# Transformer block with differential attention, gated linear attention and product-key experts

A Trainium2 kernel in Tile, and a series of changes to it. Each change is traced through the code, then its result is given.

Weight blocks of [128, 1024] stream through `Stream`: a DMA on the sync queue fills `wraw`, ScalarE rounds it into `whi`, and Vector or GpSimd forms the remainder `wlo`, each tag with three slots in `W`. `product` multiplies these blocks by split activations in three matmuls per contraction tile and hands the PSUM result to a callback, which `W.later` defers to the next `W.next()` or `W.flush()`. Attention, gating and routing work runs as generators in `Jobs`, ticked between matmuls. The last phase holds sixteen [128, 256] sums as halves of eight PSUM banks over 128 expert tiles, then scales them, adds `x2` and stores. The framework derives semaphores and slot releases from the tiles' accesses, and PSUM accesses are ordered by bank within a tile.

## The kernel

This version passes the check below. Parts that the changes do not touch are left out, as marked.

~~~python
from contextlib import ExitStack
import concourse.bass as bass
import concourse.tile as tile
from concourse import mybir
from concourse._compat import with_exitstack
F32 = mybir.dt.float32
F32R = mybir.dt.float32r
U32 = mybir.dt.uint32
AF = mybir.ActivationFunctionType
OP = mybir.AluOpType
AX = mybir.AxisListType
PSUM = bass.MemoryType.PSUM
DRAM = bass.MemoryType.DRAM
D = 2048
T = 256
KT = 16
EPS = 1e-6
FMAX = 3.0e38
NGA = 8
NADA1, NADA2 = 28, 51
G0, G1 = 14, 46
C_ID, C_IOTA, C_SEL, C_END0 = 0, 128, 256, 258
# ... lines 23 to 26 left out
class Stream:
    def __init__(self, nc, pool, blocks, nraw, nsplit, look, on_pool=(), whole=()):
        self.nc, self.pool, self.blocks, self.on_pool, self.whole = nc, pool, blocks, on_pool, whole
        self.nraw, self.nsplit, self.look = nraw, nsplit, look
        self.raw, self.parts = {}, {}
        self.i = self.d = self.s = 0
        self.pend = []
    def later(self, f):
        self.pend.append(f)
    def flush(self):
        while self.pend:
            self.pend.pop(0)()
    def load_to(self, n):
        while self.d < min(n, len(self.blocks)):
            r = self.pool.tile([128, 1024], F32, name="wraw", bufs=self.nraw)
            self.nc.sync.dma_start(r, self.blocks[self.d])
            self.raw[self.d] = r
            self.d += 1
    def split_to(self, n):
        nc = self.nc
        while self.s < min(n, len(self.blocks)):
            self.load_to(self.s + self.nraw)
            r = self.raw.pop(self.s)
            if self.s in self.whole:
                self.parts[self.s] = (r, None)
                self.s += 1
                continue
            hi = self.pool.tile([128, 1024], F32R, name="whi", bufs=self.nsplit)
            lo = self.pool.tile([128, 1024], F32R, name="wlo", bufs=self.nsplit)
            nc.scalar.activation(hi, r, AF.Copy)
            e = nc.gpsimd if self.s in self.on_pool else nc.vector
            e.tensor_tensor(lo, r, hi.bitcast(F32), OP.subtract)
            self.parts[self.s] = (hi, lo)
            self.s += 1
        self.load_to(self.s + self.nraw)
    def next(self):
        self.split_to(self.i + self.look)
        p = self.parts.pop(self.i)
        self.i += 1
        self.flush()
        return p
class Jobs:
    def __init__(self):
        self.lanes = {}
    def add(self, lane, gen, wait=1):
        self.lanes.setdefault(lane, []).append([wait, gen])
    def tick(self, n=1):
        for lane in list(self.lanes.values()):
            if lane:
                j = lane[0]
                j[0] -= n
                if j[0] <= 0:
                    try:
                        j[0] = next(j[1]) or 1
                    except StopIteration:
                        lane.pop(0)
    def limit(self, lane, n):
        while len(self.lanes.get(lane, ())) > n:
            self.tick()
    def drain(self):
        while any(self.lanes.values()):
            self.tick()
@with_exitstack
def block_kernel(ctx, tc, a, out):
    nc = tc.nc
    ctx.enter_context(tc.manual_schedule())
    V, S, G, PE = nc.vector, nc.scalar, nc.gpsimd, nc.tensor
    cst = ctx.enter_context(tc.tile_pool(name="cst", bufs=1))
    wpool = ctx.enter_context(tc.tile_pool(name="wpool", bufs=1))
    dram = ctx.enter_context(tc.tile_pool(name="dram", bufs=1, space=DRAM))
    wa, br = (lambda i: [a["w_a"][2 * i], a["w_a"][2 * i + 1]]), (lambda i: [a["w_br"][i]])
    blocks, on_pool = [], set()
    for i in range(49 + NGA):
        if i == 0 or (i < 25 and i % 3 != 0) or (25 <= i < 49 and (i - 25) % 6 < 3):
            on_pool |= {len(blocks) + 1} if i < 25 and i % 3 == 1 else {len(blocks), len(blocks) + 1}
        blocks += wa(i)
    for m in range(16):
        if m + NGA < 16:
            blocks += wa(49 + m + NGA)
        on_pool |= {len(blocks), len(blocks) + 2}
        blocks += br(2 * m) + wa(65 + m) + br(2 * m + 1)
    blocks += [a["w_o"][i] for i in range(32)]
    on_pool |= set(range(len(blocks), len(blocks) + 32 + 2 * G0))
    blocks += ([a["w_q"][i] for i in (0, 2, 1, *range(3, 32))] + [a["u"][i] for i in range(256)]
               + [a["v"][i, :, q * 1024:(q + 1) * 1024] for i in range(128) for q in range(2)])
    W = Stream(nc, wpool, blocks, 3, 3, 2, on_pool)
    jobs = Jobs()
    ccols = cst.tile([128, 2, KT], F32)
    nc.sync.dma_start(ccols, a["ccols"])
    K0 = cst.tile([128, C_END0], F32)
    ident = K0[:, C_ID:C_ID + 128]
    eps = cst.tile([128, 1], F32)
    V.memset(eps, EPS)
    one = cst.tile([128, 1], F32)
    V.memset(one, 1.0)
    def rsqrt(pool, v, shape, name, ytag=None, ttag=None):
        y = pool.tile(shape, F32, name=name + "y", tag=ytag or name + "y", bufs=1)
        t = pool.tile(shape, F32, name=name + "t", tag=ttag or name + "t", bufs=1)
        S.activation(t, v, AF.Ln, bias=eps[:, 0:1])
        S.activation(y, t, AF.Exp, scale=-0.5)
        V.scalar_tensor_tensor(t, v, EPS, y, op0=OP.add, op1=OP.mult)
        V.scalar_tensor_tensor(t, t, -0.5, y, op0=OP.mult, op1=OP.mult)
        V.scalar_tensor_tensor(y, t, 1.5, y, op0=OP.add, op1=OP.mult)
        return y
    def explog():
        S.preload_act_table_set("natural_log_exp_and_others")
    def split(hi, lo, x):
        S.activation(hi, x, AF.Copy)
        V.tensor_tensor(lo, x, hi.bitcast(F32), OP.subtract)
    nlam = cst.tile([128, 1], F32)
    mid = ExitStack()
    hpool = mid.enter_context(tc.tile_pool(name="hpool", bufs=1))
    H = hpool.tile([128, 2, KT, 512], F32R)
    scd = dram.tile([16, 128], F32)
    P = hpool.tile([128, P_END], F32)
    gcols = hpool.tile([128, 64], F32)
    gpart = hpool.tile([128, 64, 2], F32)
    pst = ExitStack()
    ps = pst.enter_context(tc.tile_pool(name="ps1", bufs=1, space=PSUM))
    def sp(name):
        return ps.tile([128, 512], F32, name="sp", bufs=5)
    with ExitStack() as st:
        p0 = st.enter_context(tc.tile_pool(name="p0", bufs=1))
        whole = {i for i in range(64) if i % 8 in (2, 5)}
        crow = p0.tile([16, 128], F32, name="crow", tag="sq", bufs=2)
        nc.scalar.dma_start(crow, a["c_row"])
        A = Stream(nc, p0, [a["ada1"][i] for i in range(64)], 5, 4, 3, (), whole)
# ... lines 154 to 156 left out
        gs1 = p0.tile([128, KT, 2], F32)
        ada1 = p0.tile([128, 32, 2], F32)
        o2048 = p0.tile([128, 128], F32)
        G.memset(o2048, 1.0 / 2048)
        xs = p0.tile([128, KT, 512], F32)
        sc = p0.tile([128, 2, KT], F32)
        cm = p0.tile([128, KT, 128], F32R)
        G.memset(cm.bitcast(F32), 0.0)
        cf = p0.tile([128, KT, 4], F32)
# ... lines 166 to 177 left out
        tot = p0.tile([128, 512], F32)
        def cols_job(g):
            r = rows.pop(g)
            for j in range(4):
                PE.matmul(acols[:, 4 * g + j, :], r[0:4, j * 128:(j + 1) * 128],
                          K0[0:4, C_SEL:C_SEL + 2], start=True, stop=True)
            yield 1
            c = slice(4 * g, 4 * g + 4)
            V.tensor_tensor(ada1[:, c], acols[:, c],
                            P[:, P_ADAB:P_ADAB + 32][:, c, None].to_broadcast([128, 4, 2]), OP.add)
            if g >= 4:
                k0 = 4 * g - 16
                V.scalar_tensor_tensor(gs1[:, k0:k0 + 4], ada1[:, c], 1.0,
                                       P[:, P_N1 + k0:P_N1 + k0 + 4][:, :, None].to_broadcast([128, 4, 2]),
                                       op0=OP.add, op1=OP.mult)
                jobs.add("h", h_job(k0), 1)
        def h_job(k0):
            while normed[0] < k0 + 4:
                yield 1
# ... lines 197 to 208 left out
        def norm_job():
# ... lines 210 to 214 left out
            for k in range(KT):
                if k == 0:
                    S.activation(tot, xs[:, 0], AF.Square)
                else:
                    sq = p0.tile([128, 512], F32, name="sq", bufs=2)
# ... lines 220 to 225 left out
            yield 2
            for k in range(0, KT, 2):
                G.tensor_tensor(xs[:, k:k + 2], xs[:, k:k + 2],
                                rstd[:, None, :].to_broadcast([128, 2, 512]), OP.mult)
                normed[0] = k + 2
                yield 1
        def lam_job():
            lamv = p0.tile([128, 4, 64], F32, name="lamv", tag="sq", bufs=2)
            nc.sync.dma_start(lamv, a["lam"][None].to_broadcast([128, 4, 64]))
            yield 4
            lsum = p0.tile([128, 2], F32)
            for i in range(2):
                V.scalar_tensor_tensor(lamv[:, 2 * i], lamv[:, 2 * i], 1.0, lamv[:, 2 * i + 1],
                                       op0=OP.mult, op1=OP.mult, accum_out=lsum[:, i:i + 1])
            S.activation(lsum, lsum, AF.Exp)
            V.tensor_tensor(nlam, lsum[:, 1:2], lsum[:, 0:1], OP.subtract)
            V.tensor_scalar(nlam, nlam, -0.2, None, op0=OP.add)
            yield
        jobs.add("norm", norm_job(), 1)
        jobs.add("norm", lam_job(), 1)
        for g in (0, 4, 1, 5, 2, 6, 3, 7):
            acc = ps.tile([128, 512], F32, name="acc", bufs=3)
            for q in range(8):
                hi, lo = A.next()
                for j in range(2):
                    k = q * 2 + j
                    c = slice(j * 512, (j + 1) * 512)
                    if lo is None:
                        PE.matmul(acc[0:4], cf[:, k], hi[:, c], start=False, stop=(k == KT - 1))
                    else:
                        PE.matmul(acc, cm[:, k], hi[:, c], start=(k == 0), stop=False)
                        PE.matmul(acc, cm[:, k], lo[:, c], start=False, stop=(k == KT - 1))
                jobs.tick()
            rows[g] = p0.tile([4, 512], F32, name="rows", bufs=1)
            S.activation(rows[g], acc[0:4], AF.Copy)
            jobs.add("cols", cols_job(g), 1)
        W.load_to(3)
        jobs.drain()
    yst = ExitStack()
    ypool = yst.enter_context(tc.tile_pool(name="ypool", bufs=1))
    o256 = ypool.tile([128, 128], F32)
    V.memset(o256, 1.0 / 256)
    YA = ypool.tile([128, 2, 8, 256], F32R)
    glr = ypool.tile([32, 512], F32)
    in2 = ExitStack()
    handoff = yst.enter_context(tc.tile_pool(name="handoff", bufs=1))
    ade = []
    def ada2_job(apool, i0, i1, wait):
        for q in range(2):
            cb = apool.tile([128, 1024], F32, name="cb")
            nc.sync.dma_start(cb, scd.rearrange("a b -> (a b)")[None, q * 1024:(q + 1) * 1024].to_broadcast([128, 1024]))
            for i in range(i0, i1):
                r = apool.tile([128, 1024], F32, name="a2", bufs=3)
                nc.sync.dma_start(r, a["ada2"][i, :, q * 1024:(q + 1) * 1024])
                ade.append((cb, i, q, r))
                if len(ade) > 2:
                    ada2_sum(*ade.pop(0))
                yield wait[i % len(wait)]
            while ade:
                ada2_sum(*ade.pop(0))
                yield 1
        c = slice(i0, i1)
        V.tensor_tensor(gcols[:, c], gpart[:, c, 0], gpart[:, c, 1], OP.add)
        V.tensor_tensor(gcols[:, c], gcols[:, c], P[:, P_ADAB + 32:P_ADAB + 96][:, c], OP.add)
    def ada2_sum(cb, i, q, r):
        V.scalar_tensor_tensor(r, r, 1.0, cb, op0=OP.mult, op1=OP.mult, accum_out=gpart[:, i, q:q + 1])
    def product(c0, n, out_, rhs=None, nk=KT):
        acc = ps.tile([128, 512], F32, name="acc", bufs=3)
        for k in range(nk):
            if k % 8 == 0:
                hi, lo = W.next()
            h = hi[:, (k % 8) * 128:(k % 8) * 128 + 128]
            l = lo[:, (k % 8) * 128:(k % 8) * 128 + 128]
            src = H if rhs is None else rhs
            mh, ml = src[:, 0, k, c0:c0 + n], src[:, 1, k, c0:c0 + n]
            PE.matmul(acc[:, :n], h, mh, start=(k == 0), stop=False)
            PE.matmul(acc[:, :n], h, ml, start=False, stop=False)
            PE.matmul(acc[:, :n], l, mh, start=False, stop=(k == nk - 1))
            if (k + 1) % (1024 // n) == 0:
                jobs.tick()
        W.later(lambda: out_(acc))
    def da_values(pool, vt, vh, vl):
        p = sp("vt")
        for b in range(4):
            PE.transpose(p[:, b * 128:(b + 1) * 128], vt[:, b * 128:(b + 1) * 128], ident)
        yield 1
        S.activation(vh, p, AF.Copy)
        yield 1
        V.tensor_tensor(vl, p, vh.bitcast(F32), OP.subtract)
        yield
    def newton(t, v, y):
        V.scalar_tensor_tensor(t, v, EPS, y, op0=OP.add, op1=OP.mult)
        V.scalar_tensor_tensor(t, t, -0.5, y, op0=OP.mult, op1=OP.mult)
        V.scalar_tensor_tensor(y, t, 1.5, y, op0=OP.add, op1=OP.mult)
    def da_head(pool, j, tq, sq, sk, vh, vl):
# ... lines 321 to 327 left out
        rk = pool.tile([128, 512], F32, name="rk", tag="sk", bufs=2)
        tk_ = pool.tile([128, 512], F32, name="rkt", tag="sw", bufs=1)
        rq = pool.tile([128, 4], F32, name="rq", bufs=2)
        tq_ = pool.tile([128, 4], F32, name="rqt", bufs=2)
# ... lines 332 to 340 left out
        sw = pool.tile([128, 2, 256], F32, name="sw", bufs=1)
# ... lines 342 to 348 left out
        mx = pool.tile([128, 4], F32, name="mx", bufs=2)
        z = pool.tile([128, 4], F32, name="z", bufs=2)
        r = pool.tile([128, 4], F32, name="r", bufs=2)
        ah = pool.tile([128, 4, 256], F32R, name="ah", bufs=1)
        al = pool.tile([128, 4, 256], F32R, name="al", bufs=1)
        sc, pt = {}, {}
        def scores(b):
            for m in range(2):
                s = sc[b, m] = sp("s")
                PE.matmul(s, tq[m * 64:m * 64 + 64, 512 + b * 128:640 + b * 128],
                          tq[m * 64:m * 64 + 64, 0:512], start=True, stop=True)
        def maxima(b):
            for m in range(2):
                V.reduce_max(mx[:, 2 * b + m:2 * b + m + 1], sc[b, m], axis=AX.X)
            c = slice(2 * b, 2 * b + 2)
            V.scalar_tensor_tensor(mx[:, c], mx[:, c], -1.0, rq[:, c], op0=OP.mult, op1=OP.mult)
        def exps(b):
            pt[b] = pool.tile([128, 2, 512], F32, name="pt", bufs=2)
            for m in range(2):
                i = 2 * b + m
                S.activation(pt[b][:, m], sc[b, m], AF.Exp, bias=mx[:, i:i + 1], scale=rq[:, i:i + 1],
                             accum_out=z[:, i:i + 1])
        def combine(b):
            c, p = 2 * b, pt[b]
            V.reciprocal(r[:, c:c + 2], z[:, c:c + 2])
            V.tensor_tensor(r[:, c + 1:c + 2], r[:, c + 1:c + 2], nlam, OP.mult)
            V.tensor_scalar(p[:, 0], p[:, 0], r[:, c:c + 1], None, op0=OP.mult)
            V.scalar_tensor_tensor(p[:, 0], p[:, 1], r[:, c + 1:c + 2], p[:, 0], op0=OP.mult, op1=OP.add)
        def turn(b):
            p = sp("at")
            for k in range(4):
                PE.transpose(p[:, k * 128:(k + 1) * 128], pt[b][:, 0, k * 128:(k + 1) * 128], ident)
            return p.rearrange("p (k q) -> p k q", k=4)
# ... lines 382 to 407 left out
    def da_out(pool, j, ah, al, vh, vl):
# ... lines 409 to 415 left out
        so = pool.tile([128, 256], F32, name="so", bufs=1)
        S.activation(so, o, AF.Square)
        og = pool.tile([128, 256], F32, name="og", bufs=1)
# ... lines 419 to 423 left out
        y = pool.tile([128, 256], F32, name="oy", bufs=1)
        t = pool.tile([128, 256], F32, name="ot", bufs=1)
        v = pool.tile([128, 256], F32, name="ov", tag="so", bufs=1)
# ... lines 427 to 440 left out
    def da_units(pool, j):
        t = {}
        def v_out(acc):
            vt = ev.tile([128, 512], F32, name="vt", bufs=2)
            S.activation(vt, acc, AF.Copy)
            jobs.limit("db", 0)
            t["vh"] = pool.tile([128, 512], F32R, name="vh", bufs=2)
            t["vl"] = pool.tile([128, 512], F32R, name="vl", bufs=2)
            jobs.add("dv", da_values(pool, vt, t["vh"], t["vl"]), 1)
        def k_out(acc):
            jobs.limit("da", 1)
            t["tq"] = pool.tile([128, 768], F32, name="tq", bufs=2)
            t["sk"] = pool.tile([128, 512], F32, name="sk", bufs=2)
            S.activation(t["sk"], acc, AF.Square)
            S.activation(t["tq"][:, 0:512], acc, AF.Copy, scale=P[:, P_KG:P_KG + 1])
        def q_out(acc):
            t["sq"] = pool.tile([128, 256], F32, name="sq", bufs=2)
            S.activation(t["sq"], acc[:, 0:256], AF.Square)
            S.activation(t["tq"][:, 512:768], acc[:, 0:256], AF.Copy, scale=P[:, P_QG:P_QG + 1])
            jobs.add("da", da_head(pool, j, t["tq"], t["sq"], t["sk"], t["vh"], t["vl"]), 1)
# ... lines 461 to 463 left out
    def gla_head(pool, h, kt, qt, vts, gr):
        def big(name, tag):
            return pool.tile([128, 512], F32, name=name, tag=tag, bufs=2)
        vn = pool.tile([128, 4, 256], F32, name="vn", bufs=1)
        bcol = [P[:, c + h:c + h + 1] for c in (P_BF, P_BB)]
        z, e, la, bt, pv = {}, {}, {}, {}, {}
        def values(u):
            pv[u] = sp("vn")
            for b in range(4):
                PE.transpose(pv[u][:, b * 128:(b + 1) * 128], vts[u][:, b * 128:(b + 1) * 128], ident)
        def values_copy(u):
            S.activation(vn[:, :, u * 128:(u + 1) * 128], pv[u].rearrange("p (b v) -> p b v", b=4), AF.Copy)
        def gate_in(d):
            z[d] = sp("z")
            PE.matmul(z[d], w2[:, d, h * 128:(h + 1) * 128], glr, start=True, stop=True)
        def gate_exp(d):
            e[d] = big("e", "X")
            S.activation(e[d], z[d], AF.Abs, bias=bcol[d])
            S.activation(e[d], e[d], AF.Exp, scale=-1.0)
        def gate_min(d):
            la[d] = big("la", "Y")
            V.tensor_scalar(la[d], z[d], bcol[d], 0.0, op0=OP.add, op1=OP.min)
        def gate_ln(d):
            S.activation(e[d], e[d], AF.Ln, bias=one[:, 0:1])
        def gate_sum(d):
            V.tensor_tensor(la[d], la[d], e[d], OP.subtract)
            bt[d] = pool.tile([128, 512], F32, name="bt", bufs=2)
            r = slice(None, None, 1 if d == 0 else -1)
            V.tensor_tensor_scan(bt[d][:, r], KG[:, C_SMF:C_SMF + 512], la[d][:, r], 0.0, op0=OP.mult, op1=OP.add)
        qi, ki, ks, dec = {}, {}, {}, {}
        def decays(d):
            b3 = bt[d].rearrange("p (c t) -> p c t", c=8)
            last = b3[:, :, 63:64] if d == 0 else b3[:, :, 0:1]
            qi[d] = pool.tile([128, 256], F32, name="q_in", bufs=2)
            ki[d] = pool.tile([128, 256], F32, name="k_in", bufs=2)
            dec[d] = pool.tile([128, 8], F32, name="de", bufs=2)
            ks[d] = big("k_st", "X")
            S.activation(qi[d], bt[d][:, 256:512], AF.Exp, scale=1.0 / 16)
            S.activation(ki[d], bt[d][:, 256:512], AF.Exp, scale=-1.0 / 16)
            S.activation(dec[d][:, :, None], last, AF.Exp, scale=1.0 / 16)
            V.tensor_tensor(ks[d].rearrange("p (c t) -> p c t", c=8), last.to_broadcast([128, 8, 64]), b3,
                            OP.subtract)
        def state_exp(d):
            S.activation(ks[d], ks[d], AF.Exp, scale=1.0 / 16)
            V.tensor_tensor(qi[d], qi[d], qt, OP.mult)
            V.tensor_tensor(ki[d], ki[d], kt[:, 256:512], OP.mult)
        def state_in(d):
            V.tensor_tensor(ks[d], ks[d], kt, OP.mult)
        am = pool.tile([128, 2, 2, 128], F32, name="am", bufs=1)
        att = {}
        def inner(d):
            if d == 0:
                att[0] = sp("att").rearrange("p (d b i) -> p d b i", d=2, b=2)
            for b in range(2):
                c = slice(b * 128, (b + 1) * 128)
                PE.matmul(att[0][:, d, b], ki[d][:, c], qi[d][:, c], start=True, stop=True)
        def inner_mask():
            for d in range(2):
                m = KG[:, (C_MF, C_MB)[d]:(C_MF, C_MB)[d] + 128].bitcast(U32)
                V.copy_predicated(am[:, d], m[:, None, :].to_broadcast([128, 2, 128]), att[0][:, d])
            V.tensor_tensor(am[:, 0], am[:, 0], am[:, 1], OP.add)
        kn, pk = {}, {}
        def turn(d):
            pk[d] = sp("kn")
            for b in range(4):
                c = slice(b * 128, (b + 1) * 128)
                PE.transpose(pk[d][:, c], ks[d][:, c], ident)
        def turn_copy(d):
            kn[d] = big("kn", "Y")
            S.activation(kn[d], pk[d], AF.Copy)
        order = {0: list(range(8)), 1: [3, 2, 1, 0, 7, 6, 5, 4]}
        states, cur, pst_ = {0: {}, 1: {}}, {}, {}
        def state_mm(d, i0):
            p = pst_[d, i0] = [sp("st") for _ in range(2)]
            for i in range(i0, min(i0 + 4, 7)):
                b, r = divmod(order[d][i], 2)
                PE.matmul(p[r][:, b % 2 * 256:b % 2 * 256 + 256], kn[d][r * 64:r * 64 + 64, b * 128:(b + 1) * 128],
                          vn[r * 64:r * 64 + 64, b], start=True, stop=True)
        def state_up(d, i0, n):
            for i in range(i0, i0 + n):
# ... lines 544 to 549 left out
                new = pool.tile([128, 256], F32, name="S", bufs=10)
# ... lines 551 to 638 left out
        y = pool.tile([128, 256], F32, name="gry", tag="k_in", bufs=2)
        t = pool.tile([128, 256], F32, name="grt", tag="k_in", bufs=2)
# ... lines 641 to 651 left out
    def gla_units(h, start):
        t = {"v": []}
        def k_out(acc):
            t["k"] = ev.tile([128, 512], F32, name="kt", bufs=2)
            S.activation(t["k"], acc, AF.Copy)
        def v_out(acc):
            vt = ev.tile([128, 512], F32, name="vt", bufs=2)
            S.activation(vt, acc, AF.Copy)
            t["v"].append(vt)
        def q_out(acc):
            t["q"] = ev.tile([128, 256], F32, name="qt", bufs=2)
            S.activation(t["q"], acc[:, 0:256], AF.Copy, scale=128.0 ** -0.5)
            t["r"] = ev.tile([128, 2, 256], F32, name="gr", bufs=2)
        def r_out(u, acc):
            S.activation(t["r"][:, u], acc[:, 0:256], AF.Copy)
            if u:
                S.activation(t["r"], t["r"], AF.Silu)
                explog()
                start(h, t["k"], t["q"], t["v"], t["r"])
# ... lines 671 to 673 left out
        product(256, 256, q_out)
        product(256, 256, lambda acc: r_out(0, acc))
        product(256, 256, lambda acc: r_out(1, acc))
    explog()
    with tc.tile_pool(name="dapool", bufs=1) as pool:
        K = pool.tile([128, C_END], F32)
        nc.sync.dma_start(K, a["consts"])
        o128 = pool.tile([128, 128], F32)
        V.memset(o128, 1.0 / 128)
        sub8 = pool.tile([128, 1], F32)
        V.tensor_scalar(sub8, P[:, P_SUB:P_SUB + 1], 0.8, None, op0=OP.mult)
        jobs.add("ada", ada2_job(pool, 0, NADA1, (3,)), 1)
        product(0, 512, lambda acc: S.activation(glr, acc[0:32], AF.Copy))
        for j in range(8):
            da_units(pool, j)
        held = []
        gla_units(0, lambda *t: held.append(t))
        W.flush()
        jobs.drain()
    ypool2 = yst.enter_context(tc.tile_pool(name="ypool2", bufs=1))
    YB = ypool2.tile([128, 2, 8, 256], F32R)
    gpool = in2.enter_context(tc.tile_pool(name="gpool", bufs=1))
    KG = gpool.tile([128, C_END2], F32)
    nc.sync.dma_start(KG, a["consts2"])
    w2 = gpool.tile([32, 2, 512], F32)
    V.memset(w2, 0.0)
    nc.sync.dma_start(w2[0:16, 0, :], a["w2f"])
    nc.sync.dma_start(w2[16:32, 1, :], a["w2b"])
    def gla_start(*t):
        jobs.limit("gla", 0)
        jobs.add("gla", gla_head(gpool, *t))
    ag = ExitStack()
    apool = ag.enter_context(tc.tile_pool(name="apool", bufs=1, side="right"))
    jobs.add("ada", ada2_job(apool, NADA1, NADA2, (2,)), 1)
    gla_start(*held[0])
    for h in range(1, 4):
        gla_units(h, gla_start)
    jobs.limit("ada", 0)
    ag.close()
    gapool = yst.enter_context(tc.tile_pool(name="gapool", bufs=1, side="right"))
    GA = {}
    def gate(m):
        def out_(acc):
            GA[m] = gapool.tile([128, 256], F32, name="ga", bufs=NGA + 2)
            S.activation(GA[m], acc[:, 0:256], AF.Copy)
        product(256, 256, out_)
    for m in range(NGA):
        gate(m)
    jobs.drain()
    in2.close()
    ap2 = ExitStack()
    jobs.add("ada", ada2_job(ap2.enter_context(tc.tile_pool(name="apool2", bufs=1)), NADA2, 64, (5,)))
    with tc.tile_pool(name="mpool", bufs=1) as pool:
        for m in range(16):
# ... lines 728 to 730 left out
            def a_out(acc, m=m, t=t):
                ga = GA.pop(m)
                S.activation(ga, ga, AF.Sigmoid)
                t["z"] = pool.tile([128, 256], F32, name="zt", bufs=2)
                V.tensor_tensor(t["z"], acc[:, 0:256], ga, OP.mult)
            def g_out(acc, t=t):
                t["g"] = pool.tile([128, 256], F32, name="gb", bufs=2)
                S.activation(t["g"], acc[:, 0:256], AF.Sigmoid)
            def b_out(acc, m=m, t=t):
                V.tensor_tensor(t["g"], acc[:, 0:256], t["g"], OP.mult)
                V.tensor_tensor(t["z"], t["z"], t["g"], OP.add)
                split(H[:, 0, m, 0:256], H[:, 1, m, 0:256], t["z"])
            product(0, 256, a_out, YA, 8)
            product(256, 256, g_out)
            product(0, 256, b_out, YB, 8)
        W.flush()
        jobs.drain()
    ap2.close()
    yst.close()
    x2d = dram.tile([128, KT, T], F32)
    tab = ctx.enter_context(tc.tile_pool(name="tab", bufs=1, side="right"))
    h2st = ExitStack()
    hp2 = h2st.enter_context(tc.tile_pool(name="hp2", bufs=1, side="right"))
    I1T = tab.tile([128, T], F32)
    I2T = tab.tile([128, T], F32)
    GT = tab.tile([128, T], F32)
    g2 = tab.tile([128, KT], F32)
    H2 = hp2.tile([128, 2, KT, T], F32R)
    V.tensor_copy(g2, gcols[:, 48:64])
    with tc.tile_pool(name="xpool", bufs=1) as pool:
        x2 = pool.tile([128, KT, T], F32)
        nc.scalar.dma_start(x2, a["x_t"])
        gs2 = pool.tile([128, KT], F32)
        V.scalar_tensor_tensor(gs2, gcols[:, 32:48], 1.0, P[:, P_N2:P_N2 + 16], op0=OP.add, op1=OP.mult)
        o2048 = pool.tile([128, 128], F32)
        V.memset(o2048, 1.0 / 2048)
        tot = pool.tile([128, T], F32)
        sq = {}
        def x_out(m, acc):
            V.scalar_tensor_tensor(x2[:, m], acc[:, 0:256], gcols[:, m:m + 1], x2[:, m], op0=OP.mult, op1=OP.add)
            if m == 0:
                S.activation(tot, x2[:, m], AF.Square)
            else:
                sq[m] = pool.tile([128, T], F32, name="sq", bufs=2)
                S.activation(sq[m], x2[:, m], AF.Square)
                if m < KT - 1:
                    G.tensor_tensor(tot, tot, sq[m], OP.add)
        explog()
        for m in range(KT):
            product(0, 256, lambda acc, m=m: x_out(m, acc))
        W.split_to(W.i + 2)
        W.flush()
        nc.scalar.dma_start(x2d, x2)
        ss = sp("ss")[:, 0:256]
        PE.matmul(ss, o2048, tot, start=True, stop=False)
        PE.matmul(ss, o2048, sq[KT - 1], start=False, stop=True)
        rs = rsqrt(pool, ss, [128, T], "n2")
        hs = {}
        def norm2(k):
            if k < KT:
                h = pool.tile([128, T], F32, name="hs", bufs=4)
                sh = gcols[:, 16 + k:17 + k]
                V.scalar_tensor_tensor(h, x2[:, k], gs2[:, k:k + 1], rs, op0=OP.mult, op1=OP.mult)
                if k % 2:
                    S.activation(h, h, AF.Identity, bias=sh)
                    S.activation(H2[:, 0, k], h, AF.Copy)
                    G.tensor_tensor(H2[:, 1, k], h, H2[:, 0, k].bitcast(F32), OP.subtract)
                else:
                    S.activation(H2[:, 0, k], h, AF.Identity, bias=sh)
                    hs[k] = h, sh
            if k - 1 in hs:
                h, sh = hs.pop(k - 1)
                V.scalar_tensor_tensor(H2[:, 1, k - 1], h, sh, H2[:, 0, k - 1].bitcast(F32),
                                       op0=OP.add, op1=OP.subtract)
        qacc = [ps.tile([128, 512], F32, name="acc", bufs=3)[:, 0:256] for i in range(2)]
        def queries(k0, w):
            for k in range(k0, k0 + 8):
                c = slice((k - k0) * 128, (k - k0) * 128 + 128)
                for i, (hi, lo) in w:
                    PE.matmul(qacc[i], hi[:, c], H2[:, 0, k], start=(k == 0), stop=False)
                    PE.matmul(qacc[i], lo[:, c], H2[:, 0, k], start=False, stop=False)
                    PE.matmul(qacc[i], hi[:, c], H2[:, 1, k], start=False, stop=(k == KT - 1))
        for k in range(11):
            if k == 5:
                W.split_to(W.i + 3)
            norm2(k)
        queries(0, [(i, W.next()) for i in range(2)])
        W.split_to(W.i + 2)
        for k in range(11, KT + 1):
            norm2(k)
        for i in range(2):
            queries(8, [(i, W.next())])
    mid.close()
    NB = 32
    act_a = ctx.enter_context(tc.tile_pool(name="act_a", bufs=1))
    A0 = act_a.tile([128, 128 - NB, T], F32)
    tst = ExitStack()
    tk = tst.enter_context(tc.tile_pool(name="tk", bufs=1))
    keys = tk.tile([128, 16, 128], F32)
    nc.scalar.dma_start(keys, a["keys_t"])
    top = tk.tile([128, 2, 128], F32)
    I1 = tk.tile([128, 2, 128], F32)
    I2 = tk.tile([128, 2, 128], F32)
    io16 = K0[:, C_IOTA:C_IOTA + 16]
    def best16(vals, idx, x):
        V.max(vals[:, 0:8], x)
        V.max_index(idx[:, 0:8], vals[:, 0:8], x)
        V.match_replace(out=x, in_to_replace=vals[:, 0:8], in_values=x, imm_value=-FMAX)
        V.max(vals[:, 8:16], x)
        V.max_index(idx[:, 8:16], vals[:, 8:16], x)
    def score(h, q):
        p = sp("sc")
        for i in range(2):
            for b in range(2):
                PE.matmul(p[:, (2 * b + i) * 128:(2 * b + i) * 128 + 128], q[i][:, b * 128:(b + 1) * 128],
                          keys[:, 2 * h + i], start=True, stop=True)
        yield 1
        s = tk.tile([128, 4, 128], F32, name="s", bufs=6)
        S.activation(s.rearrange("p a k -> p (a k)"), p, AF.Copy)
        jobs.add("route", route(h, s), 1)
        yield
    def route(h, s):
        for b in range(2):
            v = tk.tile([128, 2, 16], F32, name="v", bufs=2)
            iu = tk.tile([128, 2, 16], U32, name="iu", bufs=2)
            il = tk.tile([128, 2, 16], F32, name="il", bufs=2)
# ... lines 857 to 860 left out
            cand = tk.tile([128, 16, 16], F32, name="cand", bufs=2)
# ... lines 862 to 864 left out
            pos = tk.tile([128, 16], U32, name="pos", bufs=2)
            best16(tv, pos, cand.rearrange("p a b -> p (a b)"))
            yield 2
            pu = tk.tile([128, 2, 16], U32, name="pu", bufs=2)
            pf = tk.tile([128, 2, 16], F32, name="pf", bufs=2)
# ... lines 870 to 872 left out
            for i, dst in ((0, I1), (1, I2)):
                oh = tk.tile([128, 16, 16], F32, name="oh", bufs=2)
# ... lines 875 to 879 left out
    def weigh():
        yield 2
        t4 = top.rearrange("p b (h k) -> p b h k", h=8)
        m = tk.tile([128, 2, 8], F32, name="m")
        V.tensor_copy(m[:, :, :, None], t4[:, :, :, 0:1])
        V.tensor_tensor(t4, t4, m[:, :, :, None].to_broadcast([128, 2, 8, 16]), OP.subtract)
        yield 2
        S.activation(top, top, AF.Exp)
        yield 2
        z = tk.tile([128, 2, 8], F32, name="z")
# ... lines 890 to 895 left out
        for b in range(2):
            PE.transpose(p[:, b * 128:(b + 1) * 128], I1[:, b], ident)
            PE.transpose(p[:, 256 + b * 128:256 + (b + 1) * 128], I2[:, b], ident)
            PE.transpose(p2[:, b * 128:(b + 1) * 128], top[:, b], ident)
        S.activation(I1T, p[:, 0:256], AF.Copy)
        S.activation(I2T, p[:, 256:512], AF.Copy)
        S.activation(GT, p2[:, 0:256], AF.Copy)
        yield
    for h in range(8):
        qs = []
        def q_out(acc, h=h, qs=qs):
            q = tk.tile([128, 256], F32, name="q", bufs=4)
            S.activation(q, acc[:, 0:256], AF.Copy)
            qs.append(q)
            if len(qs) == 2:
                jobs.limit("route", 4)
                jobs.add("score", score(h, qs))
        if h == 0:
            W.later(lambda q_out=q_out: [q_out(o) for o in qacc])
        else:
            for i in range(2):
                product(0, 256, q_out, H2)
    W.flush()
    jobs.limit("score", 0)
# ... lines 920 to 922 left out
    park = dram.tile([(G1 - G0) // 2, 128, 512], F32)
    def act(i, n=1):
        t, j = (A0, i) if i < 128 - NB else (A1, i - 128 + NB)
        return t[:, j:j + n].rearrange("p a t -> p (a t)")
    def experts_in(i0, out_):
        acc = ps.tile([128, 512], F32, name="acc", bufs=3)
        for i in range(2):
            o = acc[:, i * 256:(i + 1) * 256]
            for k in range(KT):
                if k % 8 == 0:
                    hi, lo = W.next()
                c = slice((k % 8) * 128, (k % 8) * 128 + 128)
                PE.matmul(o, hi[:, c], H2[:, 0, k], start=(k == 0), stop=False)
                PE.matmul(o, hi[:, c], H2[:, 1, k], start=False, stop=False)
                PE.matmul(o, lo[:, c], H2[:, 0, k], start=False, stop=(k == KT - 1))
                if k % 4 == 3:
                    jobs.tick()
        W.later(lambda: out_(i0, acc))
    def out_first(i, acc):
        S.activation(act(i, 2), acc, AF.Gelu)
    def out_park(i, acc):
        t = pool.tile([128, 512], F32, name="gelu")
        S.activation(t, acc, AF.Gelu)
        nc.scalar.dma_start(park[(i - G0) // 2], t)
    def out_last(i, acc):
        t = pool.tile([128, 512], F32, name="gelu")
        S.activation(t, acc, AF.Gelu)
        V.tensor_tensor(act(i, 2), act(i, 2), t, OP.mult)
    def fetch():
        for j in range((G1 - G0) // 2):
            t = pool.tile([128, 512], F32, name="back")
            nc.sync.dma_start(t, park[j])
            yield 4
            V.tensor_tensor(act(G0 + 2 * j, 2), act(G0 + 2 * j, 2), t, OP.mult)
            yield 4
    iota = K0[:, C_IOTA:C_IOTA + 128]
    def gains(pool, n):
        oh1, oh2, gp = {}, {}, {}
        def marks1(t0):
            oh1[t0] = pool.tile([128, n, 128], F32, name="oh1", bufs=3)
            V.tensor_tensor(oh1[t0], iota[:, None, :].to_broadcast([128, n, 128]),
                            I1T[:, t0:t0 + n][:, :, None].to_broadcast([128, n, 128]), OP.is_equal)
        def marks2(t0):
            oh2[t0] = pool.tile([128, n, 128], F32, name="oh2", bufs=2)
            for t in range(n):
                G.tensor_scalar(oh2[t0][:, t], iota, I2T[:, t0 + t:t0 + t + 1], None, op0=OP.is_equal)
                S.activation(oh1[t0][:, t], oh1[t0][:, t], AF.Copy, scale=GT[:, t0 + t:t0 + t + 1])
        def join(t0):
            o1, o2 = oh1.pop(t0), oh2.pop(t0)
            p = gp[t0] = sp("G")[:, 0:n * 128].rearrange("p (t i) -> p t i", t=n)
            for t in range(n):
                PE.matmul(p[:, t], o2[:, t], o1[:, t], start=True, stop=True)
        def apply(t0):
            p = gp.pop(t0)
            v = A0[:, 0:G0, t0:t0 + n].rearrange("p i t -> p t i")
            V.tensor_tensor(v, v, p[:, :, 0:G0], OP.mult)
            for t, n0, n1 in ((A0, G0, 128 - NB), (A1, 128 - NB, 128)):
                v = t[:, max(n0 - 128 + NB, 0) if t is A1 else n0:n1 if t is A0 else NB, t0:t0 + n]
                V.tensor_copy(v.rearrange("p i t -> p t i"), p[:, :, n0:n1])
        for m in range(T // n + 3):
# ... lines 983 to 989 left out
    jobs.drain()
    tst.close()
    act_b = ctx.enter_context(tc.tile_pool(name="act_b", bufs=1))
    A1 = act_b.tile([128, NB, T], F32)
    with tc.tile_pool(name="gpool", bufs=1, side="right") as pool:
# ... lines 995 to 999 left out
    with tc.tile_pool(name="lpool", bufs=1, side="right") as pool:
# ... lines 1001 to 1003 left out
        W.flush()
    h2st.close()
    pst.close()
    ps = ctx.enter_context(tc.tile_pool(name="ps2", bufs=1, space=PSUM))
    pool = ctx.enter_context(tc.tile_pool(name="vpool", bufs=1, side="right"))
    banks = [ps.tile([128, 512], F32, name=f"y{n}") for n in range(8)]
    acc = [b[:, c:c + 256] for b in banks for c in (0, 256)]
    x2 = pool.tile([128, KT, T], F32)
    nc.scalar.dma_start(x2, x2d)
    parts = {}
    def part(i):
        hi = pool.tile([128, T], F32R, name="ahi", bufs=3)
        lo = pool.tile([128, T], F32R, name="alo", bufs=3)
        split(hi, lo, act(i))
        parts[i] = (hi, lo)
    part(0)
    for i in range(128):
        if i + 1 < 128:
            part(i + 1)
        ah, al = parts.pop(i)
        for q in range(2):
            hi, lo = W.next()
            for m in range(8 * q, 8 * q + 8):
                c = slice((m % 8) * 128, (m % 8) * 128 + 128)
                for n, (w, m_) in enumerate(((hi, ah), (hi, al), (lo, ah))):
                    PE.matmul(acc[m], w[:, c], m_, start=(i == 0 and n == 0 and m % 2 == 0),
                              stop=(i == 127 and n == 2), skip_group_check=True)
                if i == 127 and m % 2:
                    y = pool.tile([128, 2, T], F32, name="y", bufs=8)
                    for j in range(2):
                        o = m - 1 + j
                        V.scalar_tensor_tensor(y[:, j], acc[o], g2[:, o:o + 1], x2[:, o], op0=OP.mult, op1=OP.add)
                    nc.sync.dma_start(out[m - 1:m + 1].rearrange("a p t -> p a t"), y)
def layout(i):
    import numpy as np
    A = {k: np.asarray(v) for k, v in i.items()}
    c = np.ascontiguousarray
    def ktiles(w):
        n = w.shape[1] // 128
        return w.reshape(-1, 8, 128, n, 128).transpose(3, 0, 2, 1, 4).reshape(n, -1, 128, 1024)
    def cols(v):
        return v.reshape(-1, 128).T
    r = {}
    ada = A["ada_w"][0]
# ... lines 1048 to 1070 left out
    r["x_t"] = c(A["x"][0].T.reshape(16, 128, 256).transpose(1, 0, 2))
    r["ctx_t"] = c(A["ctx"][0].T.reshape(16, 128, 256).transpose(1, 0, 2))
    r["ccols"] = c(np.stack([cols(A["c"][0]), cols(A["c_ctx"])], 1))
    r["c_row"] = c(A["c"][0].reshape(16, 128))
    r["lam"] = c(np.stack([A[n][0] for n in ("da_lam_q1", "da_lam_k1", "da_lam_q2", "da_lam_k2")]))
    r["w2f"], r["w2b"] = c(A["gla_w2_f"][0]), c(A["gla_w2_b"][0])
    two = lambda v: np.concatenate([v, v])[:, None]
    r["params"] = c(np.concatenate([
        cols(A["norm1_g"][0]), cols(A["norm2_g"][0]), cols(A["ada_b"][0]), two(A["da_qn_g"][0]),
        two(A["da_kn_g"][0]), cols(A["da_subln_g"][0]), cols(A["gla_b_f"][0]), cols(A["gla_b_b"][0]),
        cols(A["gla_norm_g"][0])], 1))
    k0, k, kg = (np.zeros((128, n), np.float32) for n in (C_END0, C_END, C_END2))
    p = np.arange(128)
    k0[:, C_ID:C_ID + 128] = np.eye(128)
    k0[:, C_IOTA:C_IOTA + 128] = p[None]
    k0[:, C_SEL:C_SEL + 2] = p[:, None] % 2 == np.arange(2)[None]
# ... lines 1087 to 1101 left out
def kernel(**inputs):
# ... lines 1103 to 1107 left out
    a = {n: nc.dram_tensor(n, v.shape, mybir.dt.from_np(v.dtype), kind="ExternalInput").ap()
         for n, v in arrays.items()}
    out = nc.dram_tensor("out", (KT, 128, T), F32, kind="ExternalOutput").ap()
# ... lines 1111 to 1115 left out
~~~

## The check

Each version is built for the chip and then run in the instruction-level simulator with its race detector on. The run must end, and the outputs must be finite and agree with the reference within bounds. A version can fail by a data race (a PSUM bank conflict among them), a semaphore race, a deadlock, NaN or inf, wrong values, a read of memory that it has not written, or a refusal by the build. The simulator fills memory that was never written with NaN and refuses most reads of bytes that still belong to an earlier tile. Tile gives a tile its slot at its first write; tiles of one tag take their slots in the order in which the code first writes them, while other ready work may be reordered; a deadlock over slots is found when the kernel is built.

## Change 1, to the kernel above

~~~diff
--- before.py
+++ after.py
@@ -1028,12 +1028,10 @@
                 for n, (w, m_) in enumerate(((hi, ah), (hi, al), (lo, ah))):
                     PE.matmul(acc[m], w[:, c], m_, start=(i == 0 and n == 0 and m % 2 == 0),
                               stop=(i == 127 and n == 2), skip_group_check=True)
-                if i == 127 and m % 2:
-                    y = pool.tile([128, 2, T], F32, name="y", bufs=8)
-                    for j in range(2):
-                        o = m - 1 + j
-                        V.scalar_tensor_tensor(y[:, j], acc[o], g2[:, o:o + 1], x2[:, o], op0=OP.mult, op1=OP.add)
-                    nc.sync.dma_start(out[m - 1:m + 1].rearrange("a p t -> p a t"), y)
+                if i == 127:
+                    y = pool.tile([128, T], F32, name="y", bufs=4)
+                    V.scalar_tensor_tensor(y, acc[m], g2[:, m:m + 1], x2[:, m], op0=OP.mult, op1=OP.add)
+                    nc.sync.dma_start(out[m], y)
 def layout(i):
     import numpy as np
     A = {k: np.asarray(v) for k, v in i.items()}
~~~

The final pass now scales, adds and stores each of the sixteen output tiles by itself as soon as its own matmuls are issued, using [128, T] tiles with four buffers instead of paired ones with eight. Two things are to be checked: whether the Vector read of an even acc[m] stays apart from PE writes to acc[m + 1] in the same bank, and whether each y slot is rewritten only after its store.

At `i == 127` each m gets three matmuls and then one `V.scalar_tensor_tensor` that reads `acc[m]`. For even m, `acc[m]` and `acc[m + 1]` are columns 0:256 and 256:512 of one tile in `banks`, 512 fp32 or 2 KiB, which is one bank. The Trainium skill's PSUM page says a Vector read and a TensorE write in one bank and quadrant collide even on disjoint columns. The framework orders every pair of accesses to one bank within a tile, so the three matmuls into `acc[m + 1]` wait for the read of `acc[m]`. The odd half keeps its sums, since Vector never changes the has_written bits.

The name `y` is allocated sixteen times over four slots. Tile m takes the slot of tile m - 4, whose only reader is `nc.sync.dma_start(out[m], y)` from that step, so the Vector write waits for that store to complete. The store's only data dependency is its own Vector write. The `W.next()` of `q == 0` has already split the last block, so no remaining matmul needs a weight split queued on Vector behind a `y`. Both places hold.

Verdict: it passes the check.

Result: the version passed the check.

## Change 2, on top of change 1

~~~diff
--- before.py
+++ after.py
@@ -87,7 +87,7 @@
         while any(self.lanes.values()):
             self.tick()
 @with_exitstack
-def block_kernel(ctx, tc, a, out):
+def block_kernel(ctx, tc, a, out, dbg=None):
     nc = tc.nc
     ctx.enter_context(tc.manual_schedule())
     V, S, G, PE = nc.vector, nc.scalar, nc.gpsimd, nc.tensor
@@ -261,6 +261,12 @@
             jobs.add("cols", cols_job(g), 1)
         W.load_to(3)
         jobs.drain()
+    if dbg:
+        dbg("H", H.bitcast(F32).rearrange("p a k t -> p (a k t)"))
+        if dbg.upto == 0:
+            pst.close()
+            mid.close()
+            return
     yst = ExitStack()
     ypool = yst.enter_context(tc.tile_pool(name="ypool", bufs=1))
     o256 = ypool.tile([128, 128], F32)
@@ -720,6 +726,16 @@
     for m in range(NGA):
         gate(m)
     jobs.drain()
+    if dbg:
+        dbg("YA", YA.bitcast(F32).rearrange("p a k t -> p (a k t)"))
+        dbg("YB", YB.bitcast(F32).rearrange("p a k t -> p (a k t)"))
+        dbg("gcols", gcols[:, 0:NADA2])
+        if dbg.upto == 1:
+            in2.close()
+            pst.close()
+            yst.close()
+            mid.close()
+            return
     in2.close()
     ap2 = ExitStack()
     jobs.add("ada", ada2_job(ap2.enter_context(tc.tile_pool(name="apool2", bufs=1)), NADA2, 64, (5,)))
@@ -778,13 +794,13 @@
         explog()
         for m in range(KT):
             product(0, 256, lambda acc, m=m: x_out(m, acc))
-        W.split_to(W.i + 2)
         W.flush()
         nc.scalar.dma_start(x2d, x2)
         ss = sp("ss")[:, 0:256]
         PE.matmul(ss, o2048, tot, start=True, stop=False)
         PE.matmul(ss, o2048, sq[KT - 1], start=False, stop=True)
         rs = rsqrt(pool, ss, [128, T], "n2")
+        W.split_to(W.i + 3)
         hs = {}
         def norm2(k):
             if k < KT:
@@ -811,8 +827,6 @@
                     PE.matmul(qacc[i], lo[:, c], H2[:, 0, k], start=False, stop=False)
                     PE.matmul(qacc[i], hi[:, c], H2[:, 1, k], start=False, stop=(k == KT - 1))
         for k in range(11):
-            if k == 5:
-                W.split_to(W.i + 3)
             norm2(k)
         queries(0, [(i, W.next()) for i in range(2)])
         W.split_to(W.i + 2)
@@ -821,6 +835,8 @@
         for i in range(2):
             queries(8, [(i, W.next())])
     mid.close()
+    if dbg:
+        dbg("h2", H2.bitcast(F32).rearrange("p a k t -> p (a k t)"))
     NB = 32
     act_a = ctx.enter_context(tc.tile_pool(name="act_a", bufs=1))
     A0 = act_a.tile([128, 128 - NB, T], F32)
@@ -911,7 +927,7 @@
                 jobs.limit("route", 4)
                 jobs.add("score", score(h, qs))
         if h == 0:
-            W.later(lambda q_out=q_out: [q_out(o) for o in qacc])
+            W.later(lambda: [q_out(o) for o in qacc])
         else:
             for i in range(2):
                 product(0, 256, q_out, H2)
@@ -1028,10 +1044,11 @@
                 for n, (w, m_) in enumerate(((hi, ah), (hi, al), (lo, ah))):
                     PE.matmul(acc[m], w[:, c], m_, start=(i == 0 and n == 0 and m % 2 == 0),
                               stop=(i == 127 and n == 2), skip_group_check=True)
-                if i == 127:
-                    y = pool.tile([128, T], F32, name="y", bufs=4)
-                    V.scalar_tensor_tensor(y, acc[m], g2[:, m:m + 1], x2[:, m], op0=OP.mult, op1=OP.add)
-                    nc.sync.dma_start(out[m], y)
+                if i == 127 and m % 2:
+                    for o in (m - 1, m):
+                        y = pool.tile([128, T], F32, name="y", bufs=4)
+                        V.scalar_tensor_tensor(y, acc[o], g2[:, o:o + 1], x2[:, o], op0=OP.mult, op1=OP.add)
+                        nc.sync.dma_start(out[o], y)
 def layout(i):
     import numpy as np
     A = {k: np.asarray(v) for k, v in i.items()}
~~~

The change adds optional dbg hooks, moves the W.split_to look-ahead after rsqrt, drops the default argument from the h == 0 lambda, and stores outputs singly after each pair. Two things are to be checked: whether splitting to W.i + 3 fits the three whi and wlo slots, and whether the deferred lambda calls head 0's q_out on qacc when W.flush runs it.

Let b be `W.i` after the last `w_o` product. Its final `W.next()` ran with `self.i` = b - 1 and `look` = 2, so block b is already split. `W.split_to(W.i + 3)` adds b + 1 and b + 2, in the slots of b - 2 and b - 1, whose matmuls are issued and need nothing later. Three blocks fit three slots.

`W.later(lambda: [q_out(o) for o in qacc])` only appends, and `q_out` is looked up when the lambda runs. Nothing flushes before h = 1, where `def q_out(acc, h=h, qs=qs)` rebinds the name. Then `product` calls `W.next()`, and the flush gives both `qacc` tiles to head 1's `q_out`. Head 1's `qs` reaches 2 and adds `score(1, qs)`; its own products make it 3 and 4, so nothing more is added.

Scores, and so `route`, exist for heads 1 to 7 only. `weigh` views `top` with `h=8`, and `V.tensor_copy(m[:, :, :, None], t4[:, :, :, 0:1])` reads head 0's group, never written. Head 1 also ranks head 0's queries, but outputs are compared only later.

Verdict: it reads memory that it has not written, or goes out of bounds.

Result: the version read memory that it had not written, or went out of bounds.

~~~text
RuntimeError: Attempt to read data for sbuf tensor top_10437 (id: 1490) accessed memory that's potentially conflicting with
  - YB_3957 (line 700, id: 656)
~~~

## Change 3, to the kernel above

~~~diff
--- before.py
+++ after.py
@@ -87,7 +87,7 @@
         while any(self.lanes.values()):
             self.tick()
 @with_exitstack
-def block_kernel(ctx, tc, a, out):
+def block_kernel(ctx, tc, a, out, dbg=None):
     nc = tc.nc
     ctx.enter_context(tc.manual_schedule())
     V, S, G, PE = nc.vector, nc.scalar, nc.gpsimd, nc.tensor
@@ -261,6 +261,12 @@
             jobs.add("cols", cols_job(g), 1)
         W.load_to(3)
         jobs.drain()
+    if dbg:
+        dbg("H", H.bitcast(F32).rearrange("p a k t -> p (a k t)"))
+        if dbg.upto == 0:
+            pst.close()
+            mid.close()
+            return
     yst = ExitStack()
     ypool = yst.enter_context(tc.tile_pool(name="ypool", bufs=1))
     o256 = ypool.tile([128, 128], F32)
@@ -778,15 +784,15 @@
         explog()
         for m in range(KT):
             product(0, 256, lambda acc, m=m: x_out(m, acc))
-        W.split_to(W.i + 2)
         W.flush()
+        W.split_to(W.i + 3)
         nc.scalar.dma_start(x2d, x2)
         ss = sp("ss")[:, 0:256]
         PE.matmul(ss, o2048, tot, start=True, stop=False)
         PE.matmul(ss, o2048, sq[KT - 1], start=False, stop=True)
         rs = rsqrt(pool, ss, [128, T], "n2")
         hs = {}
-        def norm2(k):
+        for k in range(KT + 1):
             if k < KT:
                 h = pool.tile([128, T], F32, name="hs", bufs=4)
                 sh = gcols[:, 16 + k:17 + k]
@@ -802,25 +808,9 @@
                 h, sh = hs.pop(k - 1)
                 V.scalar_tensor_tensor(H2[:, 1, k - 1], h, sh, H2[:, 0, k - 1].bitcast(F32),
                                        op0=OP.add, op1=OP.subtract)
-        qacc = [ps.tile([128, 512], F32, name="acc", bufs=3)[:, 0:256] for i in range(2)]
-        def queries(k0, w):
-            for k in range(k0, k0 + 8):
-                c = slice((k - k0) * 128, (k - k0) * 128 + 128)
-                for i, (hi, lo) in w:
-                    PE.matmul(qacc[i], hi[:, c], H2[:, 0, k], start=(k == 0), stop=False)
-                    PE.matmul(qacc[i], lo[:, c], H2[:, 0, k], start=False, stop=False)
-                    PE.matmul(qacc[i], hi[:, c], H2[:, 1, k], start=False, stop=(k == KT - 1))
-        for k in range(11):
-            if k == 5:
-                W.split_to(W.i + 3)
-            norm2(k)
-        queries(0, [(i, W.next()) for i in range(2)])
-        W.split_to(W.i + 2)
-        for k in range(11, KT + 1):
-            norm2(k)
-        for i in range(2):
-            queries(8, [(i, W.next())])
     mid.close()
+    if dbg:
+        dbg("h2", H2.bitcast(F32).rearrange("p a k t -> p (a k t)"))
     NB = 32
     act_a = ctx.enter_context(tc.tile_pool(name="act_a", bufs=1))
     A0 = act_a.tile([128, 128 - NB, T], F32)
@@ -911,7 +901,16 @@
                 jobs.limit("route", 4)
                 jobs.add("score", score(h, qs))
         if h == 0:
-            W.later(lambda q_out=q_out: [q_out(o) for o in qacc])
+            acc = [ps.tile([128, 512], F32, name="acc", bufs=3)[:, 0:256] for i in range(2)]
+            for k0, units in ((0, (0, 1)), (8, (0,)), (8, (1,))):
+                w = [(i, W.next()) for i in units]
+                for k in range(8):
+                    c = slice(k * 128, (k + 1) * 128)
+                    for i, (hi, lo) in w:
+                        PE.matmul(acc[i], hi[:, c], H2[:, 0, k0 + k], start=(k0 + k == 0), stop=False)
+                        PE.matmul(acc[i], lo[:, c], H2[:, 0, k0 + k], start=False, stop=False)
+                        PE.matmul(acc[i], hi[:, c], H2[:, 1, k0 + k], start=False, stop=(k0 + k == KT - 1))
+            W.later(lambda acc=acc, q_out=q_out: [q_out(o) for o in acc])
         else:
             for i in range(2):
                 product(0, 256, q_out, H2)
@@ -1029,11 +1028,10 @@
                     PE.matmul(acc[m], w[:, c], m_, start=(i == 0 and n == 0 and m % 2 == 0),
                               stop=(i == 127 and n == 2), skip_group_check=True)
                 if i == 127 and m % 2:
-                    y = pool.tile([128, 2, T], F32, name="y", bufs=8)
-                    for j in range(2):
-                        o = m - 1 + j
-                        V.scalar_tensor_tensor(y[:, j], acc[o], g2[:, o:o + 1], x2[:, o], op0=OP.mult, op1=OP.add)
-                    nc.sync.dma_start(out[m - 1:m + 1].rearrange("a p t -> p a t"), y)
+                    for o in (m - 1, m):
+                        y = pool.tile([128, T], F32, name="y", bufs=4)
+                        V.scalar_tensor_tensor(y, acc[o], g2[:, o:o + 1], x2[:, o], op0=OP.mult, op1=OP.add)
+                        nc.sync.dma_start(out[o], y)
 def layout(i):
     import numpy as np
     A = {k: np.asarray(v) for k, v in i.items()}
~~~

The change adds dbg hooks, runs the second norm as one loop, moves head 0's query matmuls after mid.close() into the head loop, and stores outputs one tile at a time. Two things are to be checked: whether the units order matches the w_q block order 0, 2, 1, 3, and whether the whi and wlo blocks held at once fit three slots after W.split_to(W.i + 3).

The stream lists `w_q` as `(0, 2, 1, *range(3, 32))`, and `product` for later heads takes two successive blocks for k 0 to 7 and 8 to 15, so blocks 2t and 2t + 1 are the halves of query tile t. The units `(0, (0, 1))`, `(8, (0,))`, `(8, (1,))` take blocks 0 and 2 for k 0 to 7, then 1 for tile 0 and 3 for tile 1. Each meets its own k range in `H2`, which lives in `hp2` and outlasts `mid.close()`. The deferred lambda binds `acc` and head 0's `q_out` as defaults.

Let b be `W.i` after the last `w_o` product, which already split block b. `W.split_to(W.i + 3)` adds b + 1 and b + 2 in slots freed by the two last `w_o` blocks, whose matmuls are issued. In the head loop the first two `W.next()` calls split nothing. The third splits b + 3 into b's slot and the fourth b + 4 into that of b + 1, after the matmuls reading b and b + 1 were issued. Every slot wait points backwards, and three slots suffice.

Verdict: it passes the check.

Result: the version passed the check.

## Change 4, on top of change 3

~~~diff
--- before.py
+++ after.py
@@ -42,9 +42,9 @@
             self.nc.sync.dma_start(r, self.blocks[self.d])
             self.raw[self.d] = r
             self.d += 1
-    def split_to(self, n):
+    def next(self):
         nc = self.nc
-        while self.s < min(n, len(self.blocks)):
+        while self.s < min(self.i + self.look, len(self.blocks)):
             self.load_to(self.s + self.nraw)
             r = self.raw.pop(self.s)
             if self.s in self.whole:
@@ -59,8 +59,6 @@
             self.parts[self.s] = (hi, lo)
             self.s += 1
         self.load_to(self.s + self.nraw)
-    def next(self):
-        self.split_to(self.i + self.look)
         p = self.parts.pop(self.i)
         self.i += 1
         self.flush()
@@ -726,6 +724,16 @@
     for m in range(NGA):
         gate(m)
     jobs.drain()
+    if dbg:
+        dbg("YA", YA.bitcast(F32).rearrange("p a k t -> p (a k t)"))
+        dbg("YB", YB.bitcast(F32).rearrange("p a k t -> p (a k t)"))
+        dbg("gcols", gcols[:, 0:NADA2])
+        if dbg.upto == 1:
+            in2.close()
+            pst.close()
+            yst.close()
+            mid.close()
+            return
     in2.close()
     ap2 = ExitStack()
     jobs.add("ada", ada2_job(ap2.enter_context(tc.tile_pool(name="apool2", bufs=1)), NADA2, 64, (5,)))
@@ -781,11 +789,9 @@
                 S.activation(sq[m], x2[:, m], AF.Square)
                 if m < KT - 1:
                     G.tensor_tensor(tot, tot, sq[m], OP.add)
-        explog()
         for m in range(KT):
             product(0, 256, lambda acc, m=m: x_out(m, acc))
         W.flush()
-        W.split_to(W.i + 3)
         nc.scalar.dma_start(x2d, x2)
         ss = sp("ss")[:, 0:256]
         PE.matmul(ss, o2048, tot, start=True, stop=False)
@@ -794,20 +800,12 @@
         hs = {}
         for k in range(KT + 1):
             if k < KT:
-                h = pool.tile([128, T], F32, name="hs", bufs=4)
-                sh = gcols[:, 16 + k:17 + k]
-                V.scalar_tensor_tensor(h, x2[:, k], gs2[:, k:k + 1], rs, op0=OP.mult, op1=OP.mult)
-                if k % 2:
-                    S.activation(h, h, AF.Identity, bias=sh)
-                    S.activation(H2[:, 0, k], h, AF.Copy)
-                    G.tensor_tensor(H2[:, 1, k], h, H2[:, 0, k].bitcast(F32), OP.subtract)
-                else:
-                    S.activation(H2[:, 0, k], h, AF.Identity, bias=sh)
-                    hs[k] = h, sh
-            if k - 1 in hs:
-                h, sh = hs.pop(k - 1)
-                V.scalar_tensor_tensor(H2[:, 1, k - 1], h, sh, H2[:, 0, k - 1].bitcast(F32),
-                                       op0=OP.add, op1=OP.subtract)
+                hs[k] = pool.tile([128, T], F32, name="hs", bufs=3)
+                V.scalar_tensor_tensor(hs[k], x2[:, k], gs2[:, k:k + 1], rs, op0=OP.mult, op1=OP.mult)
+                S.activation(H2[:, 0, k], hs[k], AF.Identity, bias=gcols[:, 16 + k:17 + k])
+            if k > 0:
+                V.scalar_tensor_tensor(H2[:, 1, k - 1], hs.pop(k - 1), gcols[:, 15 + k:16 + k],
+                                       H2[:, 0, k - 1].bitcast(F32), op0=OP.add, op1=OP.subtract)
     mid.close()
     if dbg:
         dbg("h2", H2.bitcast(F32).rearrange("p a k t -> p (a k t)"))
@@ -902,11 +900,11 @@
                 jobs.add("score", score(h, qs))
         if h == 0:
             acc = [ps.tile([128, 512], F32, name="acc", bufs=3)[:, 0:256] for i in range(2)]
-            for k0, units in ((0, (0, 1)), (8, (0,)), (8, (1,))):
-                w = [(i, W.next()) for i in units]
+            for k0 in (0, 8):
+                w = [W.next() for i in range(2)]
                 for k in range(8):
                     c = slice(k * 128, (k + 1) * 128)
-                    for i, (hi, lo) in w:
+                    for i, (hi, lo) in enumerate(w):
                         PE.matmul(acc[i], hi[:, c], H2[:, 0, k0 + k], start=(k0 + k == 0), stop=False)
                         PE.matmul(acc[i], lo[:, c], H2[:, 0, k0 + k], start=False, stop=False)
                         PE.matmul(acc[i], hi[:, c], H2[:, 1, k0 + k], start=False, stop=(k0 + k == KT - 1))
@@ -1027,11 +1025,10 @@
                 for n, (w, m_) in enumerate(((hi, ah), (hi, al), (lo, ah))):
                     PE.matmul(acc[m], w[:, c], m_, start=(i == 0 and n == 0 and m % 2 == 0),
                               stop=(i == 127 and n == 2), skip_group_check=True)
-                if i == 127 and m % 2:
-                    for o in (m - 1, m):
-                        y = pool.tile([128, T], F32, name="y", bufs=4)
-                        V.scalar_tensor_tensor(y, acc[o], g2[:, o:o + 1], x2[:, o], op0=OP.mult, op1=OP.add)
-                        nc.sync.dma_start(out[o], y)
+                if i == 127:
+                    y = pool.tile([128, T], F32, name="y", bufs=4)
+                    V.scalar_tensor_tensor(y, acc[m], g2[:, m:m + 1], x2[:, m], op0=OP.mult, op1=OP.add)
+                    nc.sync.dma_start(out[m], y)
 def layout(i):
     import numpy as np
     A = {k: np.asarray(v) for k, v in i.items()}
~~~

The change folds split_to into next, simplifies the second norm to three hs buffers, takes head 0's query weights two blocks per half, drops an explog(), and stores each output after its own matmuls. Two things are to be checked: whether the Vector read of acc[m] never overlaps PE writes to the same bank's other half, and whether the paired W.next() calls fit three whi and wlo slots.

Each tile of `banks` is [128, 512] fp32, one 2 KiB bank, with `acc[m]` and `acc[m + 1]` as its halves for even m. At `i == 127` PE issues three matmuls into `acc[m]`, Vector reads it, and PE goes on with three into `acc[m + 1]`. Accesses to one bank within a tile are ordered, so those writes wait for the read. The read's `y` slot waits only for the store four tiles earlier, so the wait ends.

Let b be `W.i` after the last `w_o` product, with block b split. The first `w = [W.next() for i in range(2)]` splits b + 1 and b + 2 into slots whose `w_o` matmuls are issued: three blocks, three slots. The second pair splits b + 3 and b + 4 into the slots of b and b + 1, after the matmuls that read those. Blocks 0, 2, 1, 3 meet i = 0, 1 in both halves.

`hs[k]` is last read at step k + 1 and its slot returns at k + 3. The Trainium skill's ScalarE page says the back end places a table load before an activation needing one, so `explog()` is not needed.

Verdict: it passes the check.

Result: the version passed the check.

## Change 5, to the kernel above

~~~diff
--- before.py
+++ after.py
@@ -87,7 +87,7 @@
         while any(self.lanes.values()):
             self.tick()
 @with_exitstack
-def block_kernel(ctx, tc, a, out):
+def block_kernel(ctx, tc, a, out, dbg=None):
     nc = tc.nc
     ctx.enter_context(tc.manual_schedule())
     V, S, G, PE = nc.vector, nc.scalar, nc.gpsimd, nc.tensor
@@ -261,6 +261,12 @@
             jobs.add("cols", cols_job(g), 1)
         W.load_to(3)
         jobs.drain()
+    if dbg:
+        dbg("H", H.bitcast(F32).rearrange("p a k t -> p (a k t)"))
+        if dbg.upto == 0:
+            pst.close()
+            mid.close()
+            return
     yst = ExitStack()
     ypool = yst.enter_context(tc.tile_pool(name="ypool", bufs=1))
     o256 = ypool.tile([128, 128], F32)
@@ -720,6 +726,16 @@
     for m in range(NGA):
         gate(m)
     jobs.drain()
+    if dbg:
+        dbg("YA", YA.bitcast(F32).rearrange("p a k t -> p (a k t)"))
+        dbg("YB", YB.bitcast(F32).rearrange("p a k t -> p (a k t)"))
+        dbg("gcols", gcols[:, 0:NADA2])
+        if dbg.upto == 1:
+            in2.close()
+            pst.close()
+            yst.close()
+            mid.close()
+            return
     in2.close()
     ap2 = ExitStack()
     jobs.add("ada", ada2_job(ap2.enter_context(tc.tile_pool(name="apool2", bufs=1)), NADA2, 64, (5,)))
@@ -778,13 +794,13 @@
         explog()
         for m in range(KT):
             product(0, 256, lambda acc, m=m: x_out(m, acc))
-        W.split_to(W.i + 2)
         W.flush()
         nc.scalar.dma_start(x2d, x2)
         ss = sp("ss")[:, 0:256]
         PE.matmul(ss, o2048, tot, start=True, stop=False)
         PE.matmul(ss, o2048, sq[KT - 1], start=False, stop=True)
         rs = rsqrt(pool, ss, [128, T], "n2")
+        W.split_to(W.i + 3)
         hs = {}
         def norm2(k):
             if k < KT:
@@ -811,8 +827,6 @@
                     PE.matmul(qacc[i], lo[:, c], H2[:, 0, k], start=False, stop=False)
                     PE.matmul(qacc[i], hi[:, c], H2[:, 1, k], start=False, stop=(k == KT - 1))
         for k in range(11):
-            if k == 5:
-                W.split_to(W.i + 3)
             norm2(k)
         queries(0, [(i, W.next()) for i in range(2)])
         W.split_to(W.i + 2)
@@ -821,6 +835,8 @@
         for i in range(2):
             queries(8, [(i, W.next())])
     mid.close()
+    if dbg:
+        dbg("h2", H2.bitcast(F32).rearrange("p a k t -> p (a k t)"))
     NB = 32
     act_a = ctx.enter_context(tc.tile_pool(name="act_a", bufs=1))
     A0 = act_a.tile([128, 128 - NB, T], F32)
@@ -1029,11 +1045,10 @@
                     PE.matmul(acc[m], w[:, c], m_, start=(i == 0 and n == 0 and m % 2 == 0),
                               stop=(i == 127 and n == 2), skip_group_check=True)
                 if i == 127 and m % 2:
-                    y = pool.tile([128, 2, T], F32, name="y", bufs=8)
-                    for j in range(2):
-                        o = m - 1 + j
-                        V.scalar_tensor_tensor(y[:, j], acc[o], g2[:, o:o + 1], x2[:, o], op0=OP.mult, op1=OP.add)
-                    nc.sync.dma_start(out[m - 1:m + 1].rearrange("a p t -> p a t"), y)
+                    for o in (m - 1, m):
+                        y = pool.tile([128, T], F32, name="y", bufs=4)
+                        V.scalar_tensor_tensor(y, acc[o], g2[:, o:o + 1], x2[:, o], op0=OP.mult, op1=OP.add)
+                        nc.sync.dma_start(out[o], y)
 def layout(i):
     import numpy as np
     A = {k: np.asarray(v) for k, v in i.items()}
~~~

The change adds optional dbg hooks, gathers the early weight splits into one W.split_to(W.i + 3) after rsqrt, and stores each output pair through two single tiles with four y buffers. Two things are to be checked: whether the whi and wlo tiles live through queries fit three slots without a circular wait, and whether both halves of a bank have finished accumulating before Vector reads acc[o].

Let b be `W.i` after the last `w_o` product, whose final `W.next()` already split block b. `W.split_to(W.i + 3)` adds b + 1 and b + 2 in the slots of b - 2 and b - 1, whose matmuls are issued and need nothing later. The two `W.next()` calls of `queries(0, ...)` split nothing. `W.split_to(W.i + 2)` then splits b + 3 into b's slot, after the matmuls that read b and need only `H2` tiles 0 to 7, which `norm2(k)` for k below 11 has produced. The last `W.next()` puts b + 4 in the slot of b + 1, released by the same `queries(0, ...)`. No wait points forward, so there is no circle.

At `i == 127` the new loop runs only under `m % 2`, once the three matmuls of `acc[m - 1]` and the three of `acc[m]` are issued. Both reads depend on those writes, and no later matmul touches that bank. The sixteen `y` tiles cycle over four slots, and each rewrite waits for the store four tiles earlier, whose only data dependency is its own Vector write. Both places hold.

Verdict: it passes the check.

Result: the version passed the check.

## Change 6, on top of change 4

~~~diff
--- before.py
+++ after.py
@@ -1003,8 +1003,7 @@
     pst.close()
     ps = ctx.enter_context(tc.tile_pool(name="ps2", bufs=1, space=PSUM))
     pool = ctx.enter_context(tc.tile_pool(name="vpool", bufs=1, side="right"))
-    banks = [ps.tile([128, 512], F32, name=f"y{n}") for n in range(8)]
-    acc = [b[:, c:c + 256] for b in banks for c in (0, 256)]
+    acc = [ps.tile([128, 512], F32, name=f"y{n}")[:, c:c + 256] for n in range(8) for c in (0, 256)]
     x2 = pool.tile([128, KT, T], F32)
     nc.scalar.dma_start(x2, x2d)
     parts = {}
~~~

The change removes the banks list and builds acc in one comprehension that calls ps.tile for every 256-column half. Two things are to be checked: whether every tile of a y{n} tag can hold its slot while both halves accumulate until i == 127, and whether an odd acc[m], whose first matmul has no start, lies in the bank whose bits the even half's start clears.

The new comprehension evaluates `ps.tile([128, 512], F32, name=f"y{n}")` for each n and each c, so it makes sixteen tiles, two under each tag, while the pool has `bufs=1`. `acc[0]` and `acc[1]` are separate tiles of tag `y0`. `acc[0]` takes the only slot at its first matmul, i = 0, m = 0, and keeps it until its last reader, the `V.scalar_tensor_tensor` under `i == 127`. The next m at i = 0 writes `acc[1]` and needs that slot. It waits for i = 127, whose matmuls come after it on PE.

Running other matmuls first does not open the circle. The first block of `v` serves m 0 to 7 and is held for `acc[1]`; the second is held for `acc[9]`, the third again for `acc[1]`. That is all three `whi` slots, so the fourth block cannot be split, three `wraw` tiles stay full behind it, and `acc[0]` never reaches i = 127.

One slot per tag means an odd tile would occupy the bank that the even start clears, so the missing start is no fault. It is never reached: the slots are stuck.

Verdict: it deadlocks.

Result: the version deadlocked.

~~~text
DeadlockException: Deadlock detected!
Tile y0_21609 (needed by I-21643, InstMatmult from kernel.py::1025) is waiting for a slot of tag 'y0' (without tag= or offset=, a tile's tag is its name) of pool 'ps2' (bufs=1); all of that tag's slots are held by y0_21608.
Tile whi_21698 (needed by I-21700, InstActivation from kernel.py::56) is waiting for a slot of tag 'whi' (without tag= or offset=, a tile's tag is its name) of pool 'wpool' (bufs=3); all of that tag's slots are held by whi_21566, whi_21634, whi_21664.
Tile wraw_21702 (needed by I-21703, InstDMACopy from kernel.py::42) is waiting for a slot of tag 'wraw' (without tag= or offset=, a tile's tag is its name) of pool 'wpool' (bufs=3); all of that tag's slots are held by wraw_21570, wraw_21638, wraw_21668.
[cut]
~~~
